# A change to a kernel

A Trainium2 kernel in Tile for eight cores. Each change is traced through the code before it is run; then its result is given, and at the end why.

## The inputs

From the reference program:

~~~python
D_MODEL = 1024
BATCH = 1
SEQ = 512
DEPTH = 2
HEAD_DIM = 64
NA_HEADS = 8
DIFF_HEADS = 4
GQA_Q_HEADS = 8
GQA_KV_HEADS = 2
BRANCH_WIDTH = 512
N_BRANCHES = 3
D_FF = 2816
GRID_W = 64
NA_WIN_ROWS = 8
NA_WIN_COLS = 16
WINDOW = 128
BLOCK = 128
T5_BUCKETS = 32
T5_MAX_DIST = 128
T5_HEADS = DIFF_HEADS + GQA_Q_HEADS
NEG_INF = -1e30
EPS = 1e-6
PROJ_SPLITS = (
    NA_HEADS * HEAD_DIM, NA_HEADS * HEAD_DIM, NA_HEADS * HEAD_DIM,
    DIFF_HEADS * 2 * HEAD_DIM, DIFF_HEADS * 2 * HEAD_DIM, DIFF_HEADS * 2 * HEAD_DIM,
    GQA_Q_HEADS * HEAD_DIM, GQA_KV_HEADS * HEAD_DIM, GQA_KV_HEADS * HEAD_DIM,
)
W_IN_COLS = sum(PROJ_SPLITS)
PROJ_OFFSETS = tuple(sum(PROJ_SPLITS[:i + 1]) for i in range(len(PROJ_SPLITS) - 1))
kernel_name = "hybrid_parallel_gated_encoder"
_drawn_inputs = setup_float32
def setup_float32(seed: int = 0) -> dict:
    key = jax.random.key(0)
    ks = jax.random.split(key, 16)
    def nrm(k, shape, scale):
        return jax.random.normal(k, shape, jnp.float32) * scale
    return {
        "x": nrm(ks[0], (BATCH, SEQ, D_MODEL), 1.0),
        "w_in": nrm(ks[1], (DEPTH, D_MODEL, W_IN_COLS), D_MODEL ** -0.5),
        "w_branch": nrm(ks[2], (DEPTH, N_BRANCHES, BRANCH_WIDTH, D_MODEL), BRANCH_WIDTH ** -0.5),
        "w_gate": nrm(ks[3], (DEPTH, D_MODEL, N_BRANCHES * D_MODEL), D_MODEL ** -0.5),
        "b_gate": nrm(ks[4], (DEPTH, N_BRANCHES * D_MODEL), 0.02),
        "w_o": nrm(ks[5], (DEPTH, D_MODEL, D_MODEL), D_MODEL ** -0.5),
        "norm_g": 1.0 + nrm(ks[6], (DEPTH, 3, D_MODEL), 0.02),
        "final_g": 1.0 + nrm(ks[7], (D_MODEL,), 0.02),
        "ffn_w_gate": nrm(ks[8], (DEPTH, 2, D_MODEL, D_FF), D_MODEL ** -0.5),
        "ffn_w_up": nrm(ks[9], (DEPTH, 2, D_MODEL, D_FF), D_MODEL ** -0.5),
        "ffn_w_down": nrm(ks[10], (DEPTH, 2, D_FF, D_MODEL), D_FF ** -0.5),
        "na_rpb": nrm(ks[11], (DEPTH, NA_HEADS, 2 * NA_WIN_ROWS - 1, 2 * NA_WIN_COLS - 1), 0.1),
        "diff_lambda": nrm(ks[12], (DEPTH, 4, HEAD_DIM), 0.1),
        "diff_subln_g": 1.0 + nrm(ks[13], (DEPTH, 2 * HEAD_DIM), 0.02),
        "gqa_sink": nrm(ks[14], (DEPTH, GQA_Q_HEADS), 0.5),
        "rel_bias_table": nrm(ks[15], (T5_BUCKETS, T5_HEADS), 0.1),
    }
def setup_float32(seed=0):
    import zlib
    import numpy as np
    out = dict(_drawn_inputs(seed))
    spreads = {}
    factors = {'b_gate': 8.0,
     'final_g': 2.855,
     'na_rpb': 6.242,
     'diff_lambda': 2.699,
     'diff_subln_g': 4.578,
     'gqa_sink': 8.0}
    for name, (base, spread) in spreads.items():
        noise = np.random.default_rng([zlib.crc32(name.encode()), seed]).standard_normal(out[name].shape)
        drawn = base * np.exp(spread * noise) if base else spread * noise
        out[name] = __import__('jax').numpy.asarray(drawn.astype(out[name].dtype))
    for name, factor in factors.items():
        out[name] = (out[name] * factor).astype(out[name].dtype)
    return out
def setup_inputs():
    return {k: jnp.asarray(v).astype(jnp.bfloat16) for k, v in setup_float32(0).items()}
~~~

## The kernel

This version passes the check below. Parts that the changes do not touch are left out, as marked.

~~~python
import math
import ml_dtypes
import numpy as np
from concourse import bass, mybir
BF = mybir.dt.bfloat16
F32 = mybir.dt.float32
ALU = mybir.AluOpType
ACT = mybir.ActivationFunctionType
GROUPS = [list(range(8))]
EPS = 1e-6
# ... lines 11 to 22 stand in the diff
        "ffn_w_down": (None, None, a, None),
        "w_branch": (None, None, None, a),
        "w_o": (None, None, a),
        "na_rpb": (None, a, None, None),
# ... lines 27 to 33 left out
def _consts():
    bf = ml_dtypes.bfloat16
    rel = np.arange(1024) - 511
    onehot = np.concatenate(
# ... lines 38 to 43 left out
    namask = np.concatenate([m64, m64], 0).astype(bf)
# ... lines 45 to 48 left out
def kernel(tc, ins, outs):
    nc = tc.nc
    v, sc, gp, te, sy = nc.vector, nc.scalar, nc.gpsimd, nc.tensor, nc.sync
    ident_np, onehot_np, namask_np, par_np = _consts()
    d_ident = nc.inline_tensor(ident_np, name="c_ident")
    d_onehot = nc.inline_tensor(onehot_np, name="c_onehot")
    d_namask = nc.inline_tensor(namask_np, name="c_namask")
# ... lines 56 to 62 stand in the diff
        tc.sbuf_pool(name="work", bufs=2) as sp,
        tc.psum_pool(name="ps", bufs=8) as pp,
        tc.manual_schedule(engines={ET.PE, ET.DVE, ET.Activation, ET.SP}),
    ):
        def psum(dtype=F32, n=512):
# ... lines 68 to 85 stand in the diff
                    mybir.DependencyInfo(mybir.DependencyClass.Sync, mybir.DependencyReason.DATA),
                    reason="bounded prefetch",
                )
            queue.append(i)
        wg, wu, wd = {}, {}, {}
        def load_ffn(l, i):
            g = wp.tile([128, 8, 352], BF, tag="wg", bufs=2, name=f"wg{l}{i}")
            u = wp.tile([128, 8, 352], BF, tag="wu", bufs=2, name=f"wu{l}{i}")
            d = wp.tile([128, 3, 1024], BF, tag="wd", bufs=2, name=f"wd{l}{i}")
            gs = ins["ffn_w_gate"][l, i].rearrange("(k p) m -> p k m", p=128)
            us = ins["ffn_w_up"][l, i].rearrange("(k p) m -> p k m", p=128)
# ... lines 97 to 111 stand in the diff
        v.memset(tabs[32:33, 0:1], 0.0)
        v.memset(tabs[32:33, 1:2], 1.0)
        sy.dma_start(out=tabs[0:32, 0:1], in_=ins["rel_bias_table"][:, bass.ds(pid // 2, 1)])
        sy.dma_start(out=tabs[0:32, 1:2], in_=ins["rel_bias_table"][:, bass.ds(pid + 4, 1)])
        lamw = kp.tile([128, 2, 4, 64], BF, name="lamw")
# ... lines 117 to 122 left out
        sy.dma_start(out=subg[:], in_=ins["diff_subln_g"][:, :].rearrange("l p -> p l"))
# ... lines 124 to 130 left out
        sy.dma_start(out=sinkr[:], in_=ins["gqa_sink"][:, :].rearrange("l o -> o l").broadcast_to([128, 2]))
        win, wgt, wac, wbb, wo = {}, {}, {}, {}, {}
        def load_attn(l, part):
            if part == 0:
                win[l] = wp.tile([128, 8, 768], BF, tag="win", name=f"win{l}")
            w, src = win[l], ins["w_in"][l]
# ... lines 137 to 154 left out
        def load_gate(l):
# ... lines 156 to 165 left out
        def load_out(l):
# ... lines 167 to 178 left out
        ones = kp.tile([128, 128], BF, name="ones")
        v.memset(ones[:], 1.0)
        inv = kp.tile([8, 1], BF, name="inv")
# ... lines 182 to 195 stand in the diff
            ) as cc:
                incs = []
                for sem, (d, s_, mode, pat) in zip(cc.sems, items):
# ... lines 199 to 225 stand in the diff
            row = sp.tile([1, HT], BF, tag=f"row{s}", bufs=1, name="row")
# ... lines 227 to 233 stand in the diff
                    ps[:, b : b + 1], lhsT=sg[:, b * 128 : (b + 1) * 128], rhs=inv[0:8, 0:1], start=True, stop=True
                )
            t = sp.tile([128, 2], F32, tag=f"rct{s}", bufs=1, name="rct")
            v.tensor_scalar(t[:], ps[:, 0:2], EPS, None, ALU.add)
            r = sp.tile([128, 2], F32, tag=f"rc{s}", name="rc")
            gp.tensor_tensor(r[:], t[:], mhalf[:, 0:2], ALU.pow)
            return r
        def rbc(s, rc):
            dg = sp.tile([128, HT], BF, tag=f"rdg{s}", bufs=1, name="rdg")
            for b in range(2):
                v.tensor_scalar(dg[:, b * 128 : (b + 1) * 128], ident[:], rc[:, b : b + 1], None, ALU.mult)
            ps = psum()
            te.matmul(ps[:, 0:HT], lhsT=ones[:], rhs=dg[:], start=True, stop=True)
# ... lines 247 to 257 stand in the diff
                te.matmul(ps[:, 0:HT], lhsT=ident[:], rhs=got[:, r_, :], start=r_ == 0, stop=r_ == 7)
            return ps
        def ffn_half(s, l, i, inp, pend):
            g, u, d = wg[l, i], wu[l, i], wd[l, i]
            banks, gus, sis, acts = [], [], [], []
            def up(j):
                m = MS[j]
                bank = psum()
# ... lines 266 to 285 left out
            def fin(j):
                m = MS[j]
                a = sp.tile([128, HT], BF, tag=f"act{s}{j}", bufs=1, name="act")
# ... lines 289 to 295 stand in the diff
                pend.red()
            gu(0)
            if pend:
                pend.upd()
# ... lines 300 to 309 stand in the diff
                for q in range(4):
                    for e in range(2):
                        c0 = (2 * q + e) * 128
                        for j in js:
                            te.matmul(
# ... lines 315 to 322 left out
            for q in range(4):
                dst = part[:, 2 * q : 2 * q + 2, :].rearrange("p e t -> p (e t)")
                if q == 3:
                    v.tensor_copy(dst[:, 0:HT], db[q][:, 0:HT])
                    sc.copy(dst[:, HT:512], db[q][:, HT:512])
                elif q == 1:
                    v.tensor_copy(dst, db[q][:])
                else:
                    sc.copy(dst, db[q][:])
# ... lines 332 to 344 stand in the diff
            return o
        nab, bdt, bgt, neglam, subs, hb, nsink, ebs, nraw = {}, None, None, {}, {}, {}, {}, {}, {}
        t5w = None
        def t5_vectors():
            for which, scr in ((0, scr_d), (1, scr_g)):
                vec = sp.tile([128, 1024], BF, tag=f"md{which}", bufs=1, name="vec")
                tb = tabs[:, which : which + 1].broadcast_to([33, 128])
                for hf in range(2):
                    ps = psum()
# ... lines 354 to 356 left out
        def t5_load():
# ... lines 358 to 363 left out
            sy.dma_start(
                out=bgt[:], in_=scr_g[383 : 383 + 128 * 1023].rearrange("(p j) -> p j", j=1023)[:, 0:384]
            )
        def t5_end():
            nonlocal bdt
# ... lines 369 to 401 stand in the diff
            sm = kp.tile([128, 2], F32, tag="lamsm", name="lamsm")
            v.tensor_reduce(sm[:], pr[:], mybir.AxisListType.X, ALU.add)
            ex = kp.tile([128, 2], F32, tag="lamex", name="lamex")
            sc.activation(ex[:], sm[:], ACT.Exp)
            nl = kp.tile([128, 1], F32, name=f"neglam{l}")
# ... lines 407 to 412 left out
            h_ = kp.tile([128, 3], F32, name=f"hb{l}")
            v.tensor_scalar(h_[:], bgr[:, l, :], 0.5, None, ALU.mult)
            hb[l] = h_
            ns = kp.tile([128, 1], F32, name=f"nsink{l}")
            v.tensor_scalar(ns[:], sinkr[:, l : l + 1], -1.0, None, ALU.mult)
# ... lines 418 to 424 stand in the diff
                out=out_s, in0=ps, in1=bias, scale=-0.125, scalar=init, op0=ALU.add, op1=ALU.min, accum_out=nm[:]
            )
            return nm
        def expo(out_s, n, nm, tag):
            p = sp.tile([128, 512], BF, tag="p" + tag, bufs=3, name="p")
            den = sp.tile([128, 1], F32, tag="den", bufs=12, name="den")
            sc.activation(p[:, 0:n], out_s[:, 0:n], ACT.Exp, bias=nm[:], scale=-1.0, accum_out=den[:])
            return p, den
        def diag(den, extra=None):
            ri = sp.tile([128, 1], F32, tag="ri", bufs=12, name="ri")
            v.reciprocal(ri[:], den[:])
            dg = sp.tile([128, 128], BF, tag="dg", bufs=8, name="dg")
            if extra is None:
                v.tensor_scalar(dg[:], ident[:], ri[:], None, ALU.mult)
# ... lines 439 to 445 stand in the diff
                    pt[:, kt * 128 : (kt + 1) * 128],
                    lhsT=p[:, kt * 128 : (kt + 1) * 128],
                    rhs=dg[:],
                    start=True,
# ... lines 450 to 456 stand in the diff
            kac = sp.tile([128, 512], BF, tag="kac", bufs=1, name="kac")
            kd = sp.tile([128, 512], BF, tag="kd", bufs=1, name="kd")
            vt = sp.tile([128, 4, 256], BF, tag="vt", bufs=1, name="vt")
            qa, qs, rs, rcs, b1s, b2s = {}, {}, {}, {}, {}, {}
            tg = {}
            def proj_bank(s, c0):
                bank = psum()
                for e in (1, 0):
                    for k in range(8):
                        te.matmul(
                            bank[:, e * HT : (e + 1) * HT],
                            lhsT=w[:, k, c0 + e * 128 : c0 + e * 128 + 128],
                            rhs=inp[s].xg[:, k, :],
                            start=k == 0,
                            stop=k == 7,
                        )
# ... lines 473 to 479 stand in the diff
                v.tensor_tensor(kd[:, s * HT : (s + 1) * HT], b2s[s][:, HT:512], rs[s][:], ALU.mult)
            def keep_kac(s):
                v.tensor_tensor(kac[:, s * HT : (s + 1) * HT], b1s[s][:, HT:512], rs[s][:], ALU.mult)
            def keep_qd(s):
                q = sp.tile([128, HT], BF, tag=f"qd{s}", bufs=1, name="qd")
                v.tensor_tensor(q[:], b2s[s][:, 0:HT], rs[s][:], ALU.mult)
                q0 = sp.tile([128, 128], BF, tag=f"q0{s}", bufs=1, name="q0")
                v.tensor_scalar(q0[:], q[:, 0:128], par[:, 0:1], None, ALU.mult)
                qs[s] = sp.tile([128, 128], BF, tag=f"qs{s}", bufs=1, name="qs")
                v.scalar_tensor_tensor(qs[s][:], q[:, 128:256], par[:, 1:2], q0[:], ALU.mult, ALU.add)
# ... lines 490 to 498 stand in the diff
                            lhsT=inp[s].xg[:, k, b * 128 : (b + 1) * 128],
                            rhs=w[:, k, 512:768],
# ... lines 501 to 507 stand in the diff
            gbank = {}
            def gate(s, b):
                ps = psum()
                for k in range(8):
                    te.matmul(
                        ps[:, 0:HT], lhsT=wgt[l][:, k, b, :], rhs=inp[s].xg[:, k, :], start=k == 0, stop=k == 7
                    )
                gbank[s, b] = ps
            def gate_out(s, b):
                gr = sp.tile([128, HT], F32, tag="gr", bufs=3, name="gr")
                v.tensor_tensor(gr[:], gbank[s, b][:, 0:HT], rs[s][:], ALU.mult)
                t_ = sp.tile([128, HT], F32, tag=f"tg{s}{b}", bufs=1, name="tg")
                sc.activation(t_[:], gr[:], ACT.Tanh, bias=hb[l][:, b : b + 1], scale=0.5)
                tg[s, b] = t_
            def one(out, lhsT, rhs):
                te.matmul(out, lhsT=lhsT, rhs=rhs, start=True, stop=True)
            def s_diff(out, s, c, k0, k1):
                one(out, qs[s][64 * c : 64 * c + 64, :], kd[64 * c : 64 * c + 64, k0:k1])
            def s_na(out, t, k0, k1):
                one(out, qa[t // 2][0:64, (t % 2) * 128 : (t % 2) * 128 + 128], kac[0:64, k0:k1])
            def s_gqa(out, t, k0, k1):
                one(out, qa[t // 2][64:128, (t % 2) * 128 : (t % 2) * 128 + 128], kac[64:128, k0:k1])
            def b_diff(s, k0, k1):
                return bdt[:, 256 - 256 * s + k0 : 256 - 256 * s + k1]
            def b_na(t, k0, k1):
                st = 7 - 2 * t + k0 // 64
                return nab[l][:, st : st + (k1 - k0) // 64, :].rearrange("p a b -> p (a b)")
            def b_gqa(t, k0, k1):
                o = 128 * (1 - t)
# ... lines 537 to 604 stand in the diff
                    for c, (p, dg) in enumerate(((e0[0], g0), (e1_[0], g1))):
                        te.matmul(
                            pt[:, kt * 128 : (kt + 1) * 128],
                            lhsT=p[:, kt * 128 : (kt + 1) * 128],
                            rhs=dg[:],
# ... lines 610 to 615 left out
            def pv_diff(ab):
# ... lines 617 to 625 left out
                sq = sp.tile([128, 128], BF, tag="dsq", name="dsq")
                ss = sp.tile([128, 1], F32, tag="dss", name="dss")
                sc.activation(sq[:], po[:, 0:128], ACT.Square, scale=128.0**-0.5, accum_out=ss[:])
                t1 = sp.tile([128, 1], F32, tag="dt1", name="dt1")
# ... lines 630 to 633 left out
            def sub_out(po):
                ob = sp.tile([128, 128], BF, tag="dob", name="dob")
                v.tensor_copy(ob[:], po[0][:, 0:128])
                return ob
            def sub_dd(po):
                dd = sp.tile([128, 128], BF, tag="ddg", name="ddg")
                v.tensor_scalar(dd[:], ident[:], po[1][:], None, ALU.mult)
                return dd
            def sub_send(s, ob, dd):
                pq = psum()
                te.matmul(pq[:, 0:128], lhsT=ob[:], rhs=dd[:], start=True, stop=True)
                dmsg = sp.tile([128, 128], BF, tag=f"dmsg{s}", bufs=1, name="dmsg")
                sc.activation(dmsg[:], pq[:, 0:128], ACT.Copy, scale=subs[l][:])
                yb = sp.tile([128, 8, 128], BF, tag=f"yb{s}", bufs=1, name="yb")
                bcasts(f"d{s}", [(yb[:], dmsg[:], "repeat", "R p f -> S p R f")])
                return yb
            def pv(py, half, b, pb, k0, nb_):
                r0, c0 = (0, 0) if half == 0 else (64, 192)
                for kt in range(nb_):
                    te.matmul(
# ... lines 654 to 657 left out
                        stop=kt == nb_ - 1,
                    )
            def y_send(s, py):
                ymsg = sp.tile([128, HT], BF, tag=f"ymsg{s}", bufs=1, name="ymsg")
                sc.copy(ymsg[:], py[:, 0:HT])
# ... lines 663 to 735 stand in the diff
                    te.matmul(
                        pa[:, 0:HT], lhsT=wac[l][0:64, r_, :], rhs=yac[0:64, r_, :], start=r_ == 0, stop=r_ == 7
                    )
                    te.matmul(
                        pc[:, 0:HT], lhsT=wac[l][64:128, r_, :], rhs=yac[64:128, r_, :], start=r_ == 0, stop=r_ == 7
# ... lines 741 to 756 left out
                mm = sp.tile([128, HT], BF, tag=f"mm{s}", bufs=1, name="mm")
                v.tensor_tensor(mm[:], ms[0][:], ms[2][:], ALU.add)
                md = sp.tile([128, 8, HT], BF, tag=f"md{s}", bufs=1, name="md")
                bcasts(f"m{s}", [(md[:], mm[:], "repeat", "R p f -> S p R f")])
                return md
            def out_mm(md):
                ps = psum()
# ... lines 764 to 803 stand in the diff
            na_end(l)
        for l in range(2):
            if l == 0:
                load_ffn(1, 0)
                load_out(1)
            cur = attention(l, cur, cur[1], 3 * l + 2)
            if l == 0:
# ... lines 811 to 825 stand in the diff
                if b == 0:
                    v.tensor_scalar(res[:], src, rc[:, b : b + 1], None, ALU.mult)
                else:
                    sc.activation(res[:], src, ACT.Copy, scale=rc[:, b : b + 1])
                t0 = s * HT + b * 128
                sy.dma_start(out=outs[0][0, t0 : t0 + 128, :], in_=res[:].rearrange("p r f -> p (r f)"))
~~~

## The check

Each version is built for the chip and then run in the instruction-level simulator with its race detector on. The run must end, and the outputs must be finite and agree with the reference within bounds. A version can fail by a data race, a semaphore race, a deadlock, NaN or inf, wrong values, a read of memory that it has not written, or a refusal by the build. The simulator fills memory that was never written with NaN and refuses most reads of bytes that still belong to an earlier tile. Tile gives a tile its slot at its first write; tiles of one tag take their slots in the order in which the code first writes them, while other ready work may be reordered; a deadlock over slots is found when the kernel is built.

## Change 1, to the kernel above

~~~diff
--- before.py
+++ after.py
@@ -11,12 +11,11 @@
 HT = 256
 NEG = -1e30
 DEPTH = 3
+FREE = 22
 ET = mybir.EngineType
 def input_shard_spec():
     a = ("core_a", "core_b", "hbm")
     return {
-        "x": (None, None, a),
-        "norm_g": (None, None, a),
         "final_g": (a,),
         "ffn_w_gate": (None, None, None, a),
         "ffn_w_up": (None, None, None, a),
@@ -56,7 +55,8 @@
     d_par = nc.inline_tensor(par_np, name="c_par")
     scr_d = nc.dram_tensor("scr_d", (128 * 1024 + 1024,), BF)
     scr_g = nc.dram_tensor("scr_g", (128 * 1024 + 1024,), BF)
-    scr_n = [nc.dram_tensor(f"scr_n{l}", (128 * 2048,), BF) for l in range(2)]
+    REP = 132
+    scr_n = [nc.dram_tensor(f"scr_n{l}", (REP * 465,), BF) for l in range(2)]
     with (
         tc.sbuf_pool(name="wts", bufs=1) as wp,
         tc.sbuf_pool(name="keep", bufs=1) as kp,
@@ -68,18 +68,24 @@
             return pp.tile([128, n], dtype, tag="ps", name="ps")
         def bc_cols(ap, n):
             return ap.unsqueeze(1).broadcast_to([ap.shape[0], n, ap.shape[1]])
-        pid = sy.partition_id()
+        xa = [sp.tile([128, 2, 1024], BF, tag=f"got{s}", bufs=1, name="xa") for s in range(2)]
+        def load_x(s):
+            sy.dma_start(
+                out=xa[s][:], in_=ins["x"][0, s * HT : (s + 1) * HT, :].rearrange("(b p) f -> p b f", p=128)
+            )
+        load_x(0)
         ident = kp.tile([128, 128], BF, name="ident")
-        sy.dma_start(out=ident[:], in_=d_ident[:, :])
-        xin = kp.tile([128, 4, 128], BF, name="xin")
-        sy.dma_start(out=xin[:], in_=ins["x"][0].rearrange("(b p) f -> p b f", p=128))
-        graw = kp.tile([128, 7], BF, name="graw")
-        sy.dma_start(out=graw[:, 0:6], in_=ins["norm_g"][:, :, :].rearrange("l i p -> p (l i)"))
-        sy.dma_start(out=graw[:, 6:7], in_=ins["final_g"][:].unsqueeze(1))
+        sc.dma_start(out=ident[:], in_=d_ident[:, :])
+        grow = kp.tile([8, 128], BF, name="grow")
+        sc.dma_start(out=grow[:], in_=ins["norm_g"][0, 0].rearrange("(k p) -> k p", p=128))
+        onehot = kp.tile([33, 1024], BF, name="onehot")
+        sc.dma_start(out=onehot[:], in_=d_onehot[:, :])
+        namask = kp.tile([128, 64], BF, name="namask")
+        sc.dma_start(out=namask[:], in_=d_namask[:, :])
         queue = []
         def wdma(out, in_):
             i = sy.dma_start(out=out, in_=in_)
-            if len(queue) >= DEPTH:
+            if len(queue) >= FREE:
                 tc.add_manual_dep(
                     i.ins,
                     queue[-DEPTH].ins.name,
@@ -97,15 +103,21 @@
             for w, ws in ((g, gs), (u, us)):
                 for q in range(0, 8, 2):
                     wdma(w[:, q : q + 2, :], ws[:, q : q + 2, :])
+            if l == 0 and i == 0:
+                load_x(1)
             for k in range(2):
                 wdma(d[:, k, :], ins["ffn_w_down"][l, i, k * 128 : k * 128 + 128, :])
             wdma(d[0:96, 2, :], ins["ffn_w_down"][l, i, 256:352, :])
             wg[l, i], wu[l, i], wd[l, i] = g, u, d
         load_ffn(0, 0)
-        onehot = kp.tile([33, 1024], BF, name="onehot")
-        sy.dma_start(out=onehot[:], in_=d_onehot[:, :])
-        namask = kp.tile([128, 64], BF, name="namask")
-        sy.dma_start(out=namask[:], in_=d_namask[:, :])
+        pid = sy.partition_id()
+        xin = kp.tile([128, 4, 128], BF, name="xin")
+        sy.dma_start(
+            out=xin[:], in_=ins["x"][0][:, bass.ds(pid * 128, 128)].rearrange("(b p) f -> p b f", p=128)
+        )
+        graw = kp.tile([7, 128], BF, name="graw")
+        sy.dma_start(out=graw[0:6, :], in_=ins["norm_g"][:, :, bass.ds(pid * 128, 128)].rearrange("l i p -> (l i) p"))
+        sy.dma_start(out=graw[6:7, :], in_=ins["final_g"][:].unsqueeze(0))
         par = kp.tile([128, 2], F32, name="par")
         sy.dma_start(out=par[:], in_=d_par[bass.ds(pid, 1), :].broadcast_to([128, 2]))
         tabs = kp.tile([33, 2], BF, name="tabs")
@@ -182,14 +194,61 @@
         v.memset(inv[:], 1.0 / 1024)
         mhalf = kp.tile([128, 2], F32, name="mhalf")
         v.memset(mhalf[:], -0.5)
+        xres = [kp.tile([128, HT], F32, name=f"xres{s}") for s in range(2)]
         g32 = kp.tile([128, 7], F32, name="g32")
-        v.tensor_copy(g32[:], graw[:])
-        xres = [kp.tile([128, HT], F32, name=f"xres{s}") for s in range(2)]
-        for s in range(2):
+        hg32 = kp.tile([128, 7], F32, name="hg32")
+        xgo = {}
+        class Half:
+            pass
+        def own_x():
+            ps = psum(BF, 1024)
+            te.transpose(ps[:, 0:7], graw[:], ident[0:7, 0:7])
+            v.tensor_copy(g32[:], ps[:, 0:7])
+            v.tensor_scalar(hg32[:], g32[:], 0.5, None, ALU.mult)
             pt = psum(BF, 1024)
-            for b in range(2):
-                te.transpose(pt[:, b * 128 : (b + 1) * 128], xin[:, 2 * s + b, :], ident[:])
-            v.tensor_copy(xres[s][:], pt[:, 0:HT])
+            for b in range(4):
+                te.transpose(pt[:, b * 128 : (b + 1) * 128], xin[:, b, :], ident[:])
+            for s in range(2):
+                sc.copy(xres[s][:], pt[:, s * HT : (s + 1) * HT])
+                next_xg(s, 1)
+        def next_xg(s, gi):
+            t = sp.tile([128, HT], F32, tag=f"xgo{s}", bufs=1, name="xgo")
+            v.tensor_scalar(t[:], xres[s][:], g32[:, gi : gi + 1], None, ALU.mult)
+            xgo[s] = t
+        gk = kp.tile([128, 8], F32, name="gk")
+        def first_g():
+            ps = psum(BF, 1024)
+            te.transpose(ps[:, 0:8], grow[:], ident[0:8, 0:8])
+            v.tensor_copy(gk[:], ps[:, 0:8])
+        def first(s):
+            o = Half()
+            def turn_x():
+                o.bank = [psum(BF, 1024) for _ in range(2)]
+                for k in range(8):
+                    for b in range(2):
+                        c0 = (k % 4) * HT + b * 128
+                        te.transpose(
+                            o.bank[k // 4][:, c0 : c0 + 128], xa[s][:, b, k * 128 : (k + 1) * 128], ident[:]
+                        )
+            def scale_x():
+                o.xg = sp.tile([128, 8, HT], BF, tag=f"xg{s}", bufs=1, name="xg")
+                for k in range(8):
+                    src = o.bank[k // 4][:, (k % 4) * HT : (k % 4 + 1) * HT]
+                    if k % 2 == 0:
+                        v.tensor_scalar(o.xg[:, k, :], src, gk[:, k : k + 1], None, ALU.mult)
+                    else:
+                        sc.activation(o.xg[:, k, :], src, ACT.Copy, scale=gk[:, k : k + 1])
+            def norm_x():
+                ss = sp.tile([128, 2], F32, tag=f"rct{s}", bufs=1, name="ss")
+                for b in range(2):
+                    junk = sp.tile([128, 1024], BF, tag=f"yac{s}", bufs=1, name="junk")
+                    sc.activation(junk[:], xa[s][:, b, :], ACT.Square, scale=1.0 / 32, accum_out=ss[:, b : b + 1])
+                t = sp.tile([128, 2], F32, tag=f"rcu{s}", bufs=1, name="rcu")
+                gp.tensor_scalar(t[:], ss[:], EPS, None, ALU.add)
+                o.rc = sp.tile([128, 2], F32, tag=f"rc{s}", name="rc")
+                gp.tensor_tensor(o.rc[:], t[:], mhalf[:, 0:2], ALU.pow)
+            o.red, o.upd, o.ssq = turn_x, scale_x, norm_x
+            return o
         def bcasts(stream, items):
             with tc.collective(
                 replica_groups=GROUPS, shared_outs=[d for d, *_ in items], sems=len(items), stream=stream
@@ -199,27 +258,23 @@
                     incs.append(cc.remote_dma_broadcast_einops(d, s_, remote_sem=sem, **{mode: pat}))
                 for sem, inc, (d, *_) in zip(cc.sems, incs, items):
                     cc.wait_inc(sem, inc, acquire=[d])
-        def send_x(s, gi, o):
+        def add_term(s, gi, o, src):
+            msg = sp.tile([128, HT], BF, tag=f"msg{s}", bufs=1, name="msg")
+            v.scalar_tensor_tensor(msg[:], src, hg32[:, gi : gi + 1], xgo[s][:], ALU.mult, ALU.add)
             if gi == 6:
-                return send_final(s, o)
-            msg = sp.tile([128, HT], BF, tag=f"msg{s}", bufs=1, name="msg")
-            v.tensor_scalar(msg[:], xres[s][:], g32[:, gi : gi + 1], None, ALU.mult)
+                pt = psum(BF, 1024)
+                for b in range(2):
+                    te.transpose(pt[:, b * 128 : (b + 1) * 128], msg[:, b * 128 : (b + 1) * 128], ident[:])
+                on = sp.tile([128, HT], BF, tag=f"on{s}", bufs=1, name="on")
+                v.tensor_copy(on[:], pt[:, 0:HT])
+                msg = on
+            o.xg = sp.tile([128, 8, HT], BF, tag=f"xg{s}", bufs=1, name="xg")
+            bcasts(f"x{s}", [(o.xg[:], msg[:], "repeat", "R p f -> S p R f")])
+            v.scalar_tensor_tensor(xres[s][:], src, 0.5, xres[s][:], ALU.mult, ALU.add)
             o.sq = sp.tile([128, HT], BF, tag=f"sq{s}", bufs=1, name="sq")
             sc.activation(o.sq[:], xres[s][:], ACT.Square)
-            o.xg = sp.tile([128, 8, HT], BF, tag=f"xg{s}", bufs=1, name="xg")
-            bcasts(f"x{s}", [(o.xg[:], msg[:], "repeat", "R p f -> S p R f")])
-        def send_final(s, o):
-            xo = sp.tile([128, HT], BF, tag=f"msg{s}", bufs=1, name="xo")
-            v.tensor_scalar(xo[:], xres[s][:], g32[:, 6:7], None, ALU.mult)
-            o.sq = sp.tile([128, HT], BF, tag=f"sq{s}", bufs=1, name="sqo")
-            sc.activation(o.sq[:], xres[s][:], ACT.Square)
-            pt = psum(BF, 1024)
-            for b in range(2):
-                te.transpose(pt[:, b * 128 : (b + 1) * 128], xo[:, b * 128 : (b + 1) * 128], ident[:])
-            on = sp.tile([128, HT], BF, tag=f"on{s}", bufs=1, name="on")
-            v.tensor_copy(on[:], pt[:, 0:HT])
-            o.xg = sp.tile([128, 8, HT], BF, tag=f"xg{s}", bufs=1, name="od")
-            bcasts(f"x{s}", [(o.xg[:], on[:], "repeat", "R p f -> S p R f")])
+            if gi < 6:
+                next_xg(s, gi + 1)
         def send_q(s, o):
             ps = psum()
             te.matmul(ps[0:1, 0:HT], lhsT=ones[:, 0:1], rhs=o.sq[:], start=True, stop=True)
@@ -227,7 +282,10 @@
             sc.copy(row[:], ps[0:1, 0:HT])
             o.sg = sp.tile([8, HT], BF, tag=f"sg{s}", bufs=1, name="sg")
             bcasts(f"q{s}", [(o.sg[:], row[:], "repeat", "R p f -> S (R p) f")])
-        def rcol(s, sg):
+        def rcol(s, o):
+            if hasattr(o, "rc"):
+                return o.rc
+            sg = o.sg
             ps = psum()
             for b in range(2):
                 te.matmul(
@@ -247,11 +305,10 @@
             r = sp.tile([128, HT], F32, tag=f"r{s}", name="r")
             sc.copy(r[:], ps[:, 0:HT])
             return r
-        def x_update(s, ps):
-            v.scalar_tensor_tensor(xres[s][:], ps[:, 0:HT], 0.5, xres[s][:], ALU.mult, ALU.add)
+        scrap = kp.tile([128, 1], F32, name="scrap")
+        def warm_table(func):
+            sc.activation(scrap[:], mhalf[:, 0:1], func)
         MS = (128, 128, 96)
-        class Half:
-            pass
         def reduce_mm(got):
             ps = psum()
             for r_ in range(8):
@@ -289,7 +346,7 @@
                 v.tensor_tensor(a[0:m], sis[j][0:m], gus[j][0:m, 1, :], ALU.mult)
                 acts.append(a)
             up(0)
-            rc = rcol(s, inp.sg)
+            rc = rcol(s, inp)
             up(1)
             r = rbc(s, rc)
             if pend:
@@ -300,10 +357,10 @@
             up(2)
             gu(1)
             fin(0)
+            fin(1)
             if pend:
                 pend.ssq()
             gu(2)
-            fin(1)
             fin(2)
             db = [psum() for _ in range(4)]
             for js in ((0, 1), (2,)):
@@ -332,13 +389,22 @@
             got = sp.tile([128, 8, HT], BF, tag=f"got{s}", bufs=1, name="got")
             bcasts(f"a{s}", [(got[:], part[:], "rearrange", "R p S f -> S p R f")])
             return got
-        def tail(s, gi, mm):
+        def tail(s, gi, mm, got=None):
             o = Half()
             def red():
-                o.ps = mm()
+                if mm:
+                    o.ps = mm()
             def upd():
-                x_update(s, o.ps)
-                send_x(s, gi, o)
+                if mm:
+                    add_term(s, gi, o, o.ps[:, 0:HT])
+                    return
+                t4 = sp.tile([128, 4, HT], BF, tag="yac0", bufs=1, name="t4")
+                v.tensor_tensor(t4[:], got[:, 0:4, :], got[:, 4:8, :], ALU.add)
+                t2 = sp.tile([128, 2, HT], F32, tag="yac1", bufs=1, name="t2")
+                v.tensor_tensor(t2[:], t4[:, 0:2, :], t4[:, 2:4, :], ALU.add)
+                t1 = sp.tile([128, HT], F32, tag="kd", bufs=1, name="t1")
+                v.tensor_tensor(t1[:], t2[:, 0, :], t2[:, 1, :], ALU.add)
+                add_term(s, gi, o, t1[:])
             def ssq():
                 send_q(s, o)
             o.red, o.upd, o.ssq = red, upd, ssq
@@ -369,33 +435,28 @@
             bdt = kp.tile([128, 768], BF, name="bdt")
             v.tensor_scalar(bdt[:], t5w[:, 128:896], par[:, 0:1], None, ALU.mult)
             v.scalar_tensor_tensor(bdt[:], t5w[:, 0:768], par[:, 1:2], bdt[:], ALU.mult, ALU.add)
-        def na_fill(l):
-            eb = sp.tile([128, 16, 128], BF, tag=f"yac{l}", bufs=1, name="eb")
-            v.memset(eb[:], 0.0)
-            src = ins["na_rpb"][l, 0]
-            for up in range(2):
-                sy.dma_start(
-                    out=eb[64 * up : 64 * up + 64, up : up + 15, 48:79],
-                    in_=src.unsqueeze(0).broadcast_to([64, 15, 31]),
-                )
-            ebs[l] = eb
         def na_store(l):
             sy.dma_start(
-                out=scr_n[l][:].rearrange("(p j) -> p j", j=2048), in_=ebs[l][:].rearrange("p a b -> p (a b)")
+                out=scr_n[l][:].rearrange("(r j) -> r j", j=465),
+                in_=ins["na_rpb"][l, 0].rearrange("a b -> (a b)").unsqueeze(0).broadcast_to([REP, 465]),
             )
         def na_load(l):
-            raw = sp.tile([128, 16, 64], BF, tag=f"yb{l}", bufs=1, name="nraw")
+            raw = sp.tile([128, 528], BF, tag=f"yb{l}", bufs=1, name="nraw")
             for up in range(2):
-                base = up * 64 * 2048 + 63
-                view = scr_n[l][base : base + 64 * 2047].rearrange("(p j) -> p j", j=2047)
+                base = 480 - 31 * up
                 sy.dma_start(
-                    out=raw[64 * up : 64 * up + 64, 0:15, :],
-                    in_=view[:, 0 : 15 * 128].rearrange("p (a b) -> p a b", b=128)[:, :, 0:64],
+                    out=raw[64 * up : 64 * up + 64, 0:498],
+                    in_=scr_n[l][base : base + 64 * 929].rearrange("(p j) -> p j", j=929)[:, 0:498],
                 )
             nraw[l] = raw
         def na_end(l):
             nb = kp.tile([128, 15, 64], BF, name=f"nb{l}")
-            v.scalar_tensor_tensor(nb[:], nraw[l][:, 0:15, :], 8.0, bc_cols(namask[:], 15), ALU.mult, ALU.add)
+            for c0 in (0, 31, 62):
+                n = min(31, 64 - c0)
+                win_ = nraw[l][:, c0 : c0 + 465].rearrange("p (a b) -> p a b", b=31)[:, :, 0:n]
+                v.scalar_tensor_tensor(
+                    nb[:, :, c0 : c0 + n], win_, 8.0, bc_cols(namask[:, c0 : c0 + n], 15), ALU.mult, ALU.add
+                )
             nab[l] = nb
             pr = kp.tile([128, 2, 64], F32, tag="lampr", name="lampr")
             v.tensor_tensor(pr[:], lamw[:, l, 0:4:2, :], lamw[:, l, 1:4:2, :], ALU.mult)
@@ -418,7 +479,7 @@
             nsink[l] = ns
         sx_g = [kp.tile([128, 400], F32, name=f"sxg{t}") for t in range(4)]
         def score_tile(name):
-            return sp.tile([128, 512], F32, tag="sx", bufs=5, name=name)
+            return sp.tile([128, 512], F32, tag="sx", bufs=4, name=name)
         def ttr(ps, bias, init, out_s):
             nm = sp.tile([128, 1], F32, tag="nm", bufs=16, name="nm")
             v.tensor_tensor_reduce(
@@ -439,7 +500,7 @@
             else:
                 v.tensor_scalar(dg[:], ident[:], ri[:], extra, ALU.mult, ALU.mult)
             return dg
-        def turn(p, dg, nb_, tag):
+        def turn(p, dg, nb_, tag, eng=None):
             pt = psum()
             for kt in range(nb_):
                 te.matmul(
@@ -450,7 +511,7 @@
                     stop=True,
                 )
             pb = sp.tile([128, 512], BF, tag="pt" + tag, bufs=3, name="pt")
-            sc.copy(pb[:, 0 : nb_ * 128], pt[:, 0 : nb_ * 128])
+            (eng or sc.copy)(pb[:, 0 : nb_ * 128], pt[:, 0 : nb_ * 128])
             return pb
         def attention(l, inp, pend, next_gi):
             w = win[l]
@@ -473,7 +534,7 @@
                 return bank
             def proj(s):
                 b2s[s] = proj_bank(s, 256)
-                rcs[s] = rcol(s, inp[s].sg)
+                rcs[s] = rcol(s, inp[s])
                 b1s[s] = proj_bank(s, 0)
                 rs[s] = rbc(s, rcs[s])
             def keep_kd(s):
@@ -490,9 +551,12 @@
             def keep_qa(s):
                 qa[s] = sp.tile([128, HT], BF, tag=f"qac{s}", bufs=1, name="qac")
                 v.tensor_tensor(qa[s][:], b1s[s][:, 0:HT], rs[s][:], ALU.mult)
-            def values(s):
-                bv = psum()
-                for b in range(2):
+            bvs = {}
+            def values(s, bs=(0, 1)):
+                if s not in bvs:
+                    bvs[s] = psum()
+                bv = bvs[s]
+                for b in bs:
                     for k in range(8):
                         te.matmul(
                             bv[:, b * 256 : (b + 1) * 256],
@@ -501,7 +565,7 @@
                             start=k == 0,
                             stop=k == 7,
                         )
-                for b in range(2):
+                for b in bs:
                     sc.activation(
                         vt[:, 2 * s + b, :], bv[:, b * 256 : (b + 1) * 256], ACT.Copy, scale=rcs[s][:, b : b + 1]
                     )
@@ -537,68 +601,6 @@
                 return bgt[:, o + k0 : o + k1]
             GK = ((0, 256), (0, 384), (128, 512), (256, 512))
             BIG = 1e30
-            proj(0)
-            if pend:
-                pend.red()
-            keep_kd(0)
-            if pend:
-                pend.upd()
-            values(0)
-            keep_qd(0)
-            keep_kac(0)
-            keep_qa(0)
-            if pend:
-                pend.ssq()
-            gate(0, 0)
-            for t in range(4):
-                n = GK[t][1] - GK[t][0]
-                v.tensor_copy(sx_g[t][:, n : n + 1], nsink[l][:])
-            e1, e2, e3, e4 = psum(), psum(), psum(), psum()
-            s_diff(e1[:, 0:256], 0, 0, 0, 256)
-            s_diff(e2[:, 0:256], 0, 1, 0, 256)
-            s_na(e1[:, 256:512], 0, 0, 256)
-            s_gqa(e2[:, 256:512], 0, 0, 256)
-            s_na(e3[:, 0:256], 1, 0, 256)
-            s_gqa(e4[:, 0:256], 1, 0, 256)
-            xd = [score_tile("sxd") for _ in range(2)]
-            xn = [score_tile("sxn") for _ in range(2)]
-            nd0 = ttr(e1[:, 0:256], b_diff(0, 0, 256), BIG, xd[0][:, 0:256])
-            nd1 = ttr(e2[:, 0:256], b_diff(0, 0, 256), BIG, xd[1][:, 0:256])
-            nn0 = ttr(e1[:, 256:512], b_na(0, 0, 256), BIG, xn[0][:, 0:256])
-            ng0 = ttr(e2[:, 256:512], b_gqa(0, 0, 256), nsink[l][:], sx_g[0][:, 0:256])
-            nn1 = ttr(e3[:, 0:256], b_na(1, 0, 256), BIG, xn[1][:, 0:256])
-            ng1 = ttr(e4[:, 0:256], b_gqa(1, 0, 256), nsink[l][:], sx_g[1][:, 0:256])
-            eg0 = expo(sx_g[0], 257, ng0, "g")
-            gate(0, 1)
-            gate_out(0, 0)
-            gate(0, 2)
-            gate_out(0, 1)
-            gg0 = diag(eg0[1])
-            gate_out(0, 2)
-            proj(1)
-            keep_kd(1)
-            keep_kac(1)
-            l1, l2, l3 = psum(), psum(), psum()
-            values(1)
-            s_diff(l1[:, 0:256], 0, 0, 256, 512)
-            s_diff(l2[:, 0:256], 0, 1, 256, 512)
-            s_na(l1[:, 256:512], 0, 256, 512)
-            s_gqa(l2[:, 256:384], 1, 256, 384)
-            s_na(l3[:, 0:256], 1, 256, 512)
-            nd0 = ttr(l1[:, 0:256], b_diff(0, 256, 512), nd0[:], xd[0][:, 256:512])
-            ed0 = expo(xd[0], 512, nd0, "d")
-            nd1 = ttr(l2[:, 0:256], b_diff(0, 256, 512), nd1[:], xd[1][:, 256:512])
-            ed1 = expo(xd[1], 512, nd1, "d")
-            nn0 = ttr(l1[:, 256:512], b_na(0, 256, 512), nn0[:], xn[0][:, 256:512])
-            en0 = expo(xn[0], 512, nn0, "n")
-            gd0 = diag(ed0[1])
-            nn1 = ttr(l3[:, 0:256], b_na(1, 256, 512), nn1[:], xn[1][:, 256:512])
-            en1 = expo(xn[1], 512, nn1, "n")
-            gd1 = diag(ed1[1], neglam[l][:])
-            ng1 = ttr(l2[:, 256:384], b_gqa(1, 256, 384), ng1[:], sx_g[1][:, 256:384])
-            eg1 = expo(sx_g[1], 385, ng1, "g")
-            gn0 = diag(en0[1])
-            gate(1, 0)
             def turn_diff(e0, g0, e1_, g1):
                 pt = psum()
                 for kt in range(4):
@@ -663,73 +665,6 @@
                 yac = sp.tile([128, 8, HT], BF, tag=f"yac{s}", bufs=1, name="yac")
                 bcasts(f"y{s}", [(yac[:], ymsg[:], "repeat", "R p f -> S p R f")])
                 return yac
-            td = turn_diff(ed0, gd0, ed1, gd1)
-            tg0 = turn(eg0[0], gg0, 2, "g")
-            keep_qd(1)
-            tn0 = turn(en0[0], gn0, 4, "n")
-            gn1 = diag(en1[1])
-            keep_qa(1)
-            gg1 = diag(eg1[1])
-            pod = pv_diff(td)
-            ps_d = [psum(), psum()]
-            for c in range(2):
-                s_diff(ps_d[c][:], 1, c, 0, 512)
-            py = psum()
-            tn1 = turn(en1[0], gn1, 4, "n")
-            pv(py, 1, 0, tg0, 0, 2)
-            pv(py, 0, 0, tn0, 0, 4)
-            ob = sub_out(pod)
-            xd = [score_tile("sxd") for _ in range(2)]
-            nd0 = ttr(ps_d[0][:], b_diff(1, 0, 512), BIG, xd[0][:])
-            ed0 = expo(xd[0], 512, nd0, "d")
-            tg1 = turn(eg1[0], gg1, 3, "g")
-            pv(py, 0, 1, tn1, 0, 4)
-            dd = sub_dd(pod)
-            nd1 = ttr(ps_d[1][:], b_diff(1, 0, 512), BIG, xd[1][:])
-            ed1 = expo(xd[1], 512, nd1, "d")
-            yb0 = sub_send(0, ob, dd)
-            pv(py, 1, 1, tg1, 0, 3)
-            yac0 = y_send(0, py)
-            ps_n, ps_g = [psum(), psum()], [psum(), psum()]
-            s_na(ps_n[0][:], 2, 0, 512)
-            s_gqa(ps_g[0][:, 0:384], 2, 128, 512)
-            s_na(ps_n[1][:], 3, 0, 512)
-            s_gqa(ps_g[1][:, 0:256], 3, 256, 512)
-            xn = [score_tile("sxn") for _ in range(2)]
-            nn0 = ttr(ps_n[0][:], b_na(2, 0, 512), BIG, xn[0][:])
-            en0 = expo(xn[0], 512, nn0, "n")
-            gd0 = diag(ed0[1])
-            gd1 = diag(ed1[1], neglam[l][:])
-            nn1 = ttr(ps_n[1][:], b_na(3, 0, 512), BIG, xn[1][:])
-            en1 = expo(xn[1], 512, nn1, "n")
-            td = turn_diff(ed0, gd0, ed1, gd1)
-            ng0 = ttr(ps_g[0][:, 0:384], b_gqa(2, 128, 512), nsink[l][:], sx_g[2][:, 0:384])
-            eg0 = expo(sx_g[2], 385, ng0, "g")
-            gn0 = diag(en0[1])
-            ng1 = ttr(ps_g[1][:, 0:256], b_gqa(3, 256, 512), nsink[l][:], sx_g[3][:, 0:256])
-            eg1 = expo(sx_g[3], 257, ng1, "g")
-            gn1 = diag(en1[1])
-            gate(1, 1)
-            pod = pv_diff(td)
-            tn0 = turn(en0[0], gn0, 4, "n")
-            gg0 = diag(eg0[1])
-            ob = sub_out(pod)
-            tn1 = turn(en1[0], gn1, 4, "n")
-            gg1 = diag(eg1[1])
-            py = psum()
-            tg0 = turn(eg0[0], gg0, 3, "g")
-            pv(py, 0, 0, tn0, 0, 4)
-            dd = sub_dd(pod)
-            tg1 = turn(eg1[0], gg1, 2, "g")
-            pv(py, 0, 1, tn1, 0, 4)
-            yb1 = sub_send(1, ob, dd)
-            pv(py, 1, 0, tg0, 1, 3)
-            pv(py, 1, 1, tg1, 2, 2)
-            yac1 = y_send(1, py)
-            gate_out(1, 0)
-            gate_out(1, 1)
-            gate(1, 2)
-            gate_out(1, 2)
             def branches(s, yac, yb):
                 pa, pc, pb_ = psum(), psum(), psum()
                 for r_ in range(8):
@@ -764,40 +699,179 @@
                 for r_ in range(8):
                     te.matmul(ps[:, 0:HT], lhsT=wo[l][:, r_, :], rhs=md[:, r_, :], start=r_ == 0, stop=r_ == 7)
                 return ps
+            proj(0)
+            if pend:
+                pend.red()
+            keep_kd(0)
+            if pend:
+                pend.upd()
+            values(0)
+            keep_qd(0)
+            keep_kac(0)
+            keep_qa(0)
+            if pend:
+                pend.ssq()
+            gate(0, 0)
+            for t in range(4):
+                n = GK[t][1] - GK[t][0]
+                v.tensor_copy(sx_g[t][:, n : n + 1], nsink[l][:])
+            e1, e2, e3, e4 = psum(), psum(), psum(), psum()
+            s_diff(e1[:, 0:256], 0, 0, 0, 256)
+            s_diff(e2[:, 0:256], 0, 1, 0, 256)
+            s_na(e1[:, 256:512], 0, 0, 256)
+            s_gqa(e2[:, 256:512], 0, 0, 256)
+            s_na(e3[:, 0:256], 1, 0, 256)
+            s_gqa(e4[:, 0:256], 1, 0, 256)
+            xd = [score_tile("sxd") for _ in range(2)]
+            xn = [score_tile("sxn") for _ in range(2)]
+            nd0 = ttr(e1[:, 0:256], b_diff(0, 0, 256), BIG, xd[0][:, 0:256])
+            nd1 = ttr(e2[:, 0:256], b_diff(0, 0, 256), BIG, xd[1][:, 0:256])
+            nn0 = ttr(e1[:, 256:512], b_na(0, 0, 256), BIG, xn[0][:, 0:256])
+            ng0 = ttr(e2[:, 256:512], b_gqa(0, 0, 256), nsink[l][:], sx_g[0][:, 0:256])
+            nn1 = ttr(e3[:, 0:256], b_na(1, 0, 256), BIG, xn[1][:, 0:256])
+            ng1 = ttr(e4[:, 0:256], b_gqa(1, 0, 256), nsink[l][:], sx_g[1][:, 0:256])
+            eg0 = expo(sx_g[0], 257, ng0, "g")
+            gate(0, 1)
+            gate_out(0, 0)
+            gate_out(0, 1)
+            gg0 = diag(eg0[1])
+            proj(1)
+            keep_kd(1)
+            keep_kac(1)
+            values(1, (0,))
+            l1, l2, l3 = psum(), psum(), psum()
+            s_diff(l1[:, 0:256], 0, 0, 256, 512)
+            s_diff(l2[:, 0:256], 0, 1, 256, 512)
+            s_na(l1[:, 256:512], 0, 256, 512)
+            s_gqa(l2[:, 256:384], 1, 256, 384)
+            s_na(l3[:, 0:256], 1, 256, 512)
+            keep_qd(1)
+            nd0 = ttr(l1[:, 0:256], b_diff(0, 256, 512), nd0[:], xd[0][:, 256:512])
+            ed0 = expo(xd[0], 512, nd0, "d")
+            nd1 = ttr(l2[:, 0:256], b_diff(0, 256, 512), nd1[:], xd[1][:, 256:512])
+            ed1 = expo(xd[1], 512, nd1, "d")
+            values(1, (1,))
+            keep_qa(1)
+            nn0 = ttr(l1[:, 256:512], b_na(0, 256, 512), nn0[:], xn[0][:, 256:512])
+            en0 = expo(xn[0], 512, nn0, "n")
+            ps_d = [psum(), psum()]
+            for c in range(2):
+                s_diff(ps_d[c][:], 1, c, 0, 512)
+            tg0 = turn(eg0[0], gg0, 2, "g")
+            gd0 = diag(ed0[1])
+            nn1 = ttr(l3[:, 0:256], b_na(1, 256, 512), nn1[:], xn[1][:, 256:512])
+            gd1 = diag(ed1[1], neglam[l][:])
+            en1 = expo(xn[1], 512, nn1, "n")
+            gate(0, 2)
+            ng1 = ttr(l2[:, 256:384], b_gqa(1, 256, 384), ng1[:], sx_g[1][:, 256:384])
+            eg1 = expo(sx_g[1], 385, ng1, "g")
+            td = turn_diff(ed0, gd0, ed1, gd1)
+            gn0 = diag(en0[1])
+            xd = [score_tile("sxd") for _ in range(2)]
+            nd0 = ttr(ps_d[0][:], b_diff(1, 0, 512), BIG, xd[0][:])
+            ps_n, ps_g = [None, None], [None, None]
+            ps_n[0] = psum()
+            s_na(ps_n[0][:], 2, 0, 512)
+            tn0 = turn(en0[0], gn0, 4, "n")
+            gn1 = diag(en1[1])
+            gg1 = diag(eg1[1])
+            pod = pv_diff(td)
+            ed0 = expo(xd[0], 512, nd0, "d")
+            tn1 = turn(en1[0], gn1, 4, "n", v.tensor_copy)
+            ob = sub_out(pod)
+            nd1 = ttr(ps_d[1][:], b_diff(1, 0, 512), BIG, xd[1][:])
+            dd = sub_dd(pod)
+            tg1 = turn(eg1[0], gg1, 3, "g")
+            ed1 = expo(xd[1], 512, nd1, "d")
+            py = psum()
+            pv(py, 1, 0, tg0, 0, 2)
+            pv(py, 0, 0, tn0, 0, 4)
+            pv(py, 0, 1, tn1, 0, 4)
+            yb0 = sub_send(0, ob, dd)
+            pv(py, 1, 1, tg1, 0, 3)
+            yac0 = y_send(0, py)
+            xn = [score_tile("sxn") for _ in range(2)]
+            nn0 = ttr(ps_n[0][:], b_na(2, 0, 512), BIG, xn[0][:])
+            en0 = expo(xn[0], 512, nn0, "n")
+            ps_n[1], ps_g[0], ps_g[1] = psum(), psum(), psum()
+            s_na(ps_n[1][:], 3, 0, 512)
+            s_gqa(ps_g[0][:, 0:384], 2, 128, 512)
+            s_gqa(ps_g[1][:, 0:256], 3, 256, 512)
+            gd0 = diag(ed0[1])
+            gd1 = diag(ed1[1], neglam[l][:])
+            nn1 = ttr(ps_n[1][:], b_na(3, 0, 512), BIG, xn[1][:])
+            en1 = expo(xn[1], 512, nn1, "n")
+            gate(1, 0)
+            gate_out(0, 2)
+            td = turn_diff(ed0, gd0, ed1, gd1)
+            ng0 = ttr(ps_g[0][:, 0:384], b_gqa(2, 128, 512), nsink[l][:], sx_g[2][:, 0:384])
+            eg0 = expo(sx_g[2], 385, ng0, "g")
+            gn0 = diag(en0[1])
+            ng1 = ttr(ps_g[1][:, 0:256], b_gqa(3, 256, 512), nsink[l][:], sx_g[3][:, 0:256])
+            eg1 = expo(sx_g[3], 257, ng1, "g")
+            gate(1, 1)
+            gn1 = diag(en1[1])
+            pod = pv_diff(td)
+            tn0 = turn(en0[0], gn0, 4, "n")
+            gg0 = diag(eg0[1])
+            ob = sub_out(pod)
+            gg1 = diag(eg1[1])
+            tn1 = turn(en1[0], gn1, 4, "n", v.tensor_copy)
+            tg0 = turn(eg0[0], gg0, 3, "g")
+            dd = sub_dd(pod)
+            tg1 = turn(eg1[0], gg1, 2, "g")
             md0 = branches(0, yac0, yb0)
+            py = psum()
+            pv(py, 0, 0, tn0, 0, 4)
+            yb1 = sub_send(1, ob, dd)
+            pv(py, 0, 1, tn1, 0, 4)
+            pv(py, 1, 0, tg0, 1, 3)
+            pv(py, 1, 1, tg1, 2, 2)
+            yac1 = y_send(1, py)
+            gate_out(1, 0)
+            gate_out(1, 1)
+            gate(1, 2)
+            gate_out(1, 2)
+            t0 = tail(0, next_gi, lambda: out_mm(md0))
+            t0.red()
+            t0.upd()
             md1 = branches(1, yac1, yb1)
-            t0 = tail(0, next_gi, lambda: out_mm(md0))
+            t0.ssq()
             t1 = tail(1, next_gi, lambda: out_mm(md1))
-            for t in (t0, t1):
-                t.red()
-                t.upd()
-                t.ssq()
+            t1.red()
+            t1.upd()
+            t1.ssq()
+            warm_table(ACT.Silu)
             return [t0, t1]
-        def start(s):
-            o = Half()
-            send_x(s, 0, o)
-            send_q(s, o)
-            return o
-        cur = [start(s) for s in range(2)]
-        na_fill(0)
-        na_fill(1)
-        load_attn(0, 0)
-        na_store(0)
-        na_store(1)
-        load_attn(0, 1)
-        na_load(0)
-        na_load(1)
-        load_out(0)
-        def ffn(l, i, cur, pend, gi, between=None):
+        def ffn(l, i, cur, pend, gi, between=None, pe=False):
             got = ffn_half(0, l, i, cur[0], pend)
-            ta = tail(0, gi, lambda: reduce_mm(got))
+            ta = tail(0, gi, None, got)
             if between:
                 between()
             got_b = ffn_half(1, l, i, cur[1], ta)
-            return [ta, tail(1, gi, lambda: reduce_mm(got_b))]
-        cur = ffn(0, 0, cur, None, 1, t5_vectors)
+            if pe:
+                return [ta, tail(1, gi, lambda: reduce_mm(got_b))]
+            return [ta, tail(1, gi, None, got_b)]
+        def second():
+            own_x()
+            t5_vectors()
+        first_g()
+        cur = [first(0), first(1)]
+        cur[0].red()
+        cur[0].upd()
+        cur[0].ssq()
+        warm_table(ACT.Silu)
+        for l in range(2):
+            na_store(l)
+        load_attn(0, 0)
+        load_attn(0, 1)
+        for l in range(2):
+            na_load(l)
+        cur = ffn(0, 0, cur, cur[1], 1, second, pe=True)
+        warm_table(ACT.Exp)
+        load_gate(0)
         t5_load()
-        load_gate(0)
+        load_out(0)
         load_ffn(0, 1)
         t5_end()
         for l in range(2):
@@ -811,15 +885,16 @@
                 load_attn(1, 0)
                 load_attn(1, 1)
                 load_gate(1)
-            cur = ffn(l, 1, cur, None, 3 * l + 3)
+            cur = ffn(l, 1, cur, None, 3 * l + 3, pe=l == 1)
             if l == 0:
                 load_ffn(1, 1)
-                cur = ffn(1, 0, cur, cur[1], 4)
+                cur = ffn(1, 0, cur, cur[1], 4, pe=True)
+                warm_table(ACT.Exp)
         cur[1].red()
         cur[1].upd()
         cur[1].ssq()
         for s in range(2):
-            rc = rcol(s, cur[s].sg)
+            rc = rcol(s, cur[s])
             for b in range(2):
                 res = sp.tile([128, 8, 128], BF, tag=("yac", "md")[s] + str(b), bufs=1, name="res")
                 src = cur[s].xg[:, :, b * 128 : (b + 1) * 128]
~~~

### Trace

1. Hunks in order.
   - Shards: `x` and `norm_g` become whole inputs; `FREE = 22`.
   - `scr_n` becomes 132*465 elements.
   - Start: `xa` (tag `got{s}`) and `load_x`; ident, `grow`, onehot and namask load from `sc`; `wdma` threshold.
   - `load_x(1)` inside `load_ffn(0,0)`; `xin` and `graw` sliced by `pid`.
   - New `own_x`, `next_xg`, `first_g`, `first` (tags `xgo`, `xg`, `yac`, `rct`, `rcu`, `rc`).
   - `send_x` becomes `add_term`; `rcol` takes the Half; `warm_table`; `fin(1)` moves up.
   - `tail` gains a DVE sum (tags `yac0`, `yac1`, `kd`).
   - `na_fill` goes; `na_store`, `na_load` and `na_end` are re-indexed.
   - `sx` 5 to 4 buffers; `turn` takes an engine; `values` splits.
   - The attention body and the driver are reordered.

2. Inputs. Is `x[0][:, bass.ds(pid * 128, 128)]` the former shard? The other uses of `pid` (bias column, `d_par` row) take the same core index, and the broadcast's R index puts block r at `xg[:, r, :]`. `graw` rows 0..5 are `(l i)`, so row 3l+i matches `gi`; row 6 is `final_g`. `own_x` transposes [7,128] with `ident[0:7,0:7]`. The Trainium skill's PSUM page says a 2-byte transpose writes words in pairs, so an odd count zeroes the next half-word. That is column 7, and only `ps[:, 0:7]` is read. The odd count harms nothing.

3. First halves. `turn_x` puts k=0..3 into bank 0 at (k%4)*256+b*128 and k=4..7 into bank 1; the last write ends at 3*256+128+128 = 1024 BF, one 2 KiB bank. `scale_x` alternates DVE and ACT on one bank: collision? Tile serializes two engines on one bank of a tensor, so the reads are ordered. `norm_x`: Square with scale 1/32 sums x²/1024 per token, EPS is added, and the pow is on GpSimd with SBUF operands only. `o.rc` is then what `rcol` returns. For half 1 the three closures run as `pend` in `ffn_half(0)`, before `ffn_half(1)` asks for `inp.rc` and `xg`. `xa` occupies 4096 bytes in `got{s}`; its readers precede the first `got` broadcast of the same s. `gk` is filled by `first_g()` before `cur[0].upd()`.

4. Residual algebra. Old message: g*(xres + 0.5 src). New: `hg32*src + xgo` with `xgo = g*xres` before the update. Trips: `own_x` sets gi=1; `add_term` with gi=1 leaves 2; attention uses 2 and leaves 3; the chain goes 3, 4, 5, 6, and at 6 no next one is formed. `second()` runs `own_x` between the two halves, before `ta.upd()` first reads `hg32`, `xgo` and `xres`. The values agree.

5. DVE reduction. `t4` sums ranks r and r+4, `t2` pairs, `t1` the last two: all eight are counted. `t4` is bf16, a rounding similar to that of the bf16 parts themselves. Could `t1` in tag `kd` (bufs=1, 1024 bytes like `kd`) deadlock inside attention, where `keep_kd(0)` precedes `pend.upd()` and `kd` lives on? That needs a `pend` without `mm`. Both attentions receive `cur[1]` from `ffn(0,0,..., pe=True)` or `ffn(1,0,..., pe=True)`; with `mm` set, `upd` returns before `t4`. Only `ffn(0,1)` leaves a DVE tail 1, consumed by `ffn(1,0)` with no `kd` live. The danger is avoided by those two arguments.

6. NA bias. DRAM holds `rpb` repeated 132 times; 929 = 2*465-1, so row p, column j reads flat index 15 - 31*up - p + j mod 465. With j = 31a+b this is `rpb[a-up, 15-p+b]`, the old value inside the window. Outside, other finite values stand where zeros stood, at column offsets the bias table does not cover and the window mask has to exclude; the mask lines are left out, but zeros there would have needed masking too. Row wrap needs a=0 with up=1; `st` runs from 7-2t, least 1 for t=3, so a is 1..14. View end: 480+64*929 = 59936 against 61380. Unwritten read? Columns 0..497 are loaded; for c0=62, n=2, the largest read is 62+14*31+1 = 497, though the slice bound is 527 of 528. Nothing unwritten is read.

7. PSUM slots in attention, eight. After the first six `ttr` calls: two gate banks, freed by `gate_out`. `proj(1)` keeps two, `values(1,(0,))` one, `l1..l3` three: six live. `keep_qd`, second `values` and `keep_qa` free three; `l1` goes at `nn0`, leaving two. `ps_d` makes four, `tg0` five briefly. After `ng1`: `ps_d` pair and the (0,2) gate. Then `ps_n[0]`, pod and a turn reach five; later `ps_n[1]`, `ps_g` pair and gate make four; `branches(0)` adds three to two held gates. The peak never exceeds eight, so no slot cycle.

8. Split `values`: the second group's start clears bits over the bank, which the PSUM page says leaves data alone; the first group is complete, and ACT's read is ordered with the PE write by bank.

9. `sx` with four slots: `xd`, `xn` fill all. The second `xd[0]` is first written after the old `expo(xd[0])` in program order; `xn` likewise after `en0`, `en1`. Tags `pd`, `pn`, `pg` with three: the fourth tile follows the turn that freed the first. No stall loop.

10. Reads before writes: `qs[1]` from `keep_qd(1)` precedes `ps_d`; `qa[1]` precedes `ps_n[0]`; `vt` is complete before `pv_diff`; `gate_out(0,2)` precedes `branches(0)`; `gate(0,2)` and `gate(1,2)` precede the broadcasts that refill `xg0` and `xg1`.

11. Queues. `wdma` makes a transfer wait only on an earlier one of the same queue, so no cycle. `na_load` follows `na_store` through a DRAM tensor Tile tracks, replacing the old SBUF-sourced store. `load_out(0)` now follows `t5_load`, still before attention. `mhalf` is set before `warm_table`, and `scrap` is never read.

12. Space: `xgo` adds 2048 bytes and `sx` gives 2048 back; the small new tiles add well under 1 KiB.

13. Weighing: no step found a fault. The riskiest new access is `t1` in tag `kd`, closed by `pe=True` on the ffn before each attention; next the wrapped bias, closed by the 497 < 498 count. The bf16 `t4` and the unseen mask lines leave small doubt. A pass is expected.

Verdict before the run: it passes the check (chance of passing: 85 in 100).

### Result

The version passed the check.

## Why change 1 passed

A near version deadlocked:

~~~text
concourse.bass_interp.DeadlockException: Deadlock detected!
Tile t1_466 (needed by I-467, InstTensorTensor from kernel.py::406) is waiting for a slot of tag 'yb0' of pool 'work' (bufs=1); all of that tag's slots are held by nraw_228.
Tile wd10_637 (needed by I-646, InstDMACopy from kernel.py::87) is waiting for a slot of tag 'wd' of pool 'wts' (bufs=2); all of that tag's slots are held by wd00_121, wd01_584.
If the tiles on a line above must be live at the same time, raise bufs= for their tag or give some of them another tag.
[cut]
~~~

From that version to this one:

~~~diff
--- before.py
+++ after.py
@@ -403,5 +403,5 @@
                 t2 = sp.tile([128, 2, HT], F32, tag="yac1", bufs=1, name="t2")
                 v.tensor_tensor(t2[:], t4[:, 0:2, :], t4[:, 2:4, :], ALU.add)
-                t1 = sp.tile([128, HT], F32, tag="yb0", bufs=1, name="t1")
+                t1 = sp.tile([128, HT], F32, tag="kd", bufs=1, name="t1")
                 v.tensor_tensor(t1[:], t2[:, 0, :], t2[:, 1, :], ALU.add)
                 add_term(s, gi, o, t1[:])
~~~

The place most likely to break is the slot of `t1`, in the new DVE sum of `tail`. Its first use is `ta.upd()` inside `ffn(0, 0, ...)`. `na_load(0)` has by then filled `nraw` under `tag=f"yb{l}"`, and its last reader, `na_end(0)`, comes after that call and after `t5_end()`. Both are DVE work, and DVE is listed in `tc.manual_schedule`.

The near version put `t1` in `yb0`. The message says `t1_466` waits for `yb0`, held by `nraw_228`; the reads that would release `nraw` come behind `t1` in the written order, so neither can move. The `wd10_637` line is likely a consequence: `wd00_121` is still needed by the half that is stuck.

The passing line is `tag="kd"`. Before the first `ta.upd()` nothing has written that tag. A DVE tail also never runs while attention holds `kd`: each attention gets `cur[1]` from a call with `pe=True`, so `if mm:` returns before `t4`. The DVE tail left by `ffn(0, 1)` is consumed in `ffn(1, 0)`, after attention 0's last `s_diff` read of `kd`.

Deciding rule, from the message: with `bufs=1`, a new tile waits until the holder's accesses are over, so none of them may be queued behind it. The deadlock was found at build, so that version gives no program.

The trace in hindsight. Step 5 decided it: it asked whether `t1` in `kd` could block and closed that with `pe=True`. It looked at the two attentions and at `ffn(1, 0)`; at the first use, in `ffn(0, 0)`, `kd` is simply unused, a point it left unsaid. 

Recounted: 59936 against 61380, the read limit 497, `t1` and `kd` at 1024 bytes each, `xgo` 2048 bytes against one `sx` buffer. Step 7 skipped the opening of attention in its bank count; the build settles that there is no slot cycle. Step 6 rested on the left-out mask lines, and the pass settles the values, as it does the bf16 `t4` within the check's bounds. What the chip would do is not run.

To carry over. When a change borrows a `bufs=1` tag for a scratch tile, find the tag's current holder at every call and check that none of the holder's accesses is queued behind the scratch tile, be it on the same in-order engine or behind work that waits for it.
